# A change to a kernel

A Trainium2 kernel in raw Bass. Each change is traced through the code before it is run; then its result is given, and at the end why.

## The inputs

From the reference program:

~~~python
D_MODEL = 1024
BATCH = 1
SEQ = 256
DEPTH = 1
M_HEADS = 4
M_HEAD_DIM = 128
M_WIDTH = M_HEADS * M_HEAD_DIM
M_CONV = 4
M_CHUNK = 64
A_HEADS = 8
A_HEAD_DIM = 64
A_WIDTH = A_HEADS * A_HEAD_DIM
MOBA_BLOCK = 256
MOBA_TOPK = 3
Q_BLOCK = 64
ROPE_THETA = 10000.0
D_FF = ((8 * D_MODEL + 3 * 256 - 1) // (3 * 256)) * 256
N_MOD = 6
IN_SPLITS = (M_WIDTH, M_WIDTH, M_WIDTH, M_WIDTH, M_HEADS, M_HEADS, A_WIDTH, A_WIDTH, A_WIDTH, D_MODEL, D_MODEL)
D_IN = 4 * M_WIDTH + 2 * M_HEADS + 3 * A_WIDTH + 2 * D_MODEL
F_GATE_OFFSET = 4 * M_WIDTH + M_HEADS
RMS_EPS = 1e-6
POOL_WINDOWS = (2, 4, 8, 16)
N_POOL_GROUPS = len(POOL_WINDOWS)
POOL_GROUP_DIM = D_MODEL // 8
POOL_WIDTH = N_POOL_GROUPS * POOL_GROUP_DIM
SSD_WIDTH = D_MODEL
SSD_HEAD_DIM = 64
SSD_HEADS = SSD_WIDTH // SSD_HEAD_DIM
SSD_GROUPS = 2
HEADS_PER_GROUP = SSD_HEADS // SSD_GROUPS
SSD_STATE = 128
SSD_CONV = 4
SSD_CHUNK = 128
CONV_DIM = SSD_WIDTH + 2 * SSD_GROUPS * SSD_STATE
PEER_HEADS = 8
D_KEY = 256
def setup_inputs(seed=0):
    out = dict(first_inputs(seed))
    for name, value in second_inputs(seed + 1).items():
        if name != "x":
            out[name + "_2"] = value
    return out
def setup_inputs(seed=0):
    import zlib
    import numpy as np
    out = dict(_drawn_inputs(seed))
    spreads = {}
    factors = {'ada_b': 2.704,
     'norm1_g': 8.0,
     'norm2_g': 7.099,
     'conv_b': 64.0,
     'm_norm_g': 8.0,
     'norm_mix_2': 6.003,
     'norm_ffn_2': 22.064,
     'pool_b_2': 8.0,
     'pool_scale_2': 3.61,
     'conv_b_2': 21.836,
     'd_skip_2': 200.0,
     'ssd_norm_2': 36.118,
     'norm_final_2': 25.711}
    for name, (base, spread) in spreads.items():
        noise = np.random.default_rng([zlib.crc32(name.encode()), seed]).standard_normal(out[name].shape)
        drawn = base * np.exp(spread * noise) if base else spread * noise
        out[name] = jnp.asarray(drawn.astype(out[name].dtype))
    for name, factor in factors.items():
        out[name] = (out[name] * factor).astype(out[name].dtype)
    return out
~~~

## The kernel

This version passes the check below. Parts that the changes do not touch are left out, as marked.

~~~python
from contextlib import ExitStack, contextmanager
import concourse.bass as bass
from concourse import mybir
F32 = mybir.dt.float32
F32R = mybir.dt.float32r
I32 = mybir.dt.int32
U32 = mybir.dt.uint32
ALU = mybir.AluOpType
ACT = mybir.ActivationFunctionType
AX = mybir.AxisListType
P = 128
T = 256
NT = T // P
D = 1024
KC = D // P
MH, MD = 4, 128
# ... lines 17 to 22 left out
POOLS = (2, 4, 8, 16)
NPOOL = len(POOLS)
XBC = 12
MIXC = NPOOL + KC
Z2_Z, Z2_POOL = XBC, XBC + KC
QH, NK, TOPK = 8, 128, 16
EPS = 1e-6
# ... lines 30 to 39 left out
for _name, _width in (
    ("ada_b", 48), ("norm1", 8), ("norm2", 8), ("normf", 8), ("b_feat", Z_N), ("conv_w", 32), ("conv_b", 8),
    ("m_norm", 4), ("ada_b2", 48), ("norm_mix", 8), ("norm_ffn", 8), ("norm_final", 8), ("pool_b", 4),
    ("pool_scale", 4), ("conv_w2", 48), ("conv_b2", 12), ("d_skip", 8), ("ssd_norm", 8), ("b_i", 1), ("b_f", 1),
    ("dt_bias", 1), ("a_log", 1), ("inv_freq", 32),
):
    COLS[_name] = (sum(w for _, w in COLS.values()), _width)
NCOLS = sum(w for _, w in COLS.values())
STREAM = (("gates", 1), ("tok", 16), ("feat", 28), ("proj", 8), ("wout", 8), ("gateup", 44), ("down", 22),
          ("dt", 1), ("win2", 24), ("wout2", 12), ("query", 16), ("expert_down", 128), ("expert_up", 128))
UNITS = sum(n for _, n in STREAM)
# ... lines 51 to 57 stand in the diff
          ("xs_tok", 4), ("cb", 2), ("ssd", 8), ("pool", 4), ("wout2", 4), ("scores", 16), ("picksT", 3))
BANKS = 4
DVE_LOWERS = 128
DVE_FIRST = 61
DVE_LAST = 127
# ... lines 63 to 65 left out
def starts(stages):
    at, n = {}, 0
    for name, count in stages:
        at[name] = n
        n += count
    return at
A_AT, D_AT = starts(RING_A), starts(RING_D)
BESIDE_Z = {8: ("qkT", 0), 9: ("qkT", 2), 10: ("qkT", 4), 11: ("qkT", 6), 17: ("probsT", 0), 18: ("probsT", 2),
            19: ("probsT", 4), 20: ("probsT", 6), 21: ("attn", 0), 22: ("attn", 2)}
MIXER_BANKS = {}
for _u in range(2 * MH, Z_N):
    MIXER_BANKS["z", _u] = A_AT["mixers"] + len(MIXER_BANKS)
# ... lines 78 to 84 left out
class Count:
    def __init__(self):
        self.n = 0
        self.loop = None
    def value(self, back=0):
        return self.n - back if self.loop is None else self.loop + (self.n - back)
@contextmanager
def repeat(eng, times, per):
    before = {c: c.n for c in per}
# ... lines 94 to 100 left out
class Own:
    def __init__(self, eng, sem):
        self.eng, self.sem, self.count = eng, sem, Count()
    def __call__(self, ins):
        ins.then_inc(self.sem, 1)
        self.count.n += 1
        self.eng.wait_ge(self.sem, self.count.value())
class Fill:
    def __init__(self, pe, psum, ready, drained):
        self.pe, self.psum, self.ready, self.drained, self.count = pe, psum, ready, drained, Count()
    def bank(self):
        n = self.count.n
        self.count.n += 1
        assert n >= BANKS or self.count.loop is None
        if n >= BANKS:
            self.pe.wait_ge(self.drained, self.count.value(BANKS))
        return self.psum[:, n % BANKS, :]
    def full(self, ins):
        ins.then_inc(self.ready, 1)
class Empty:
    def __init__(self, eng, psum, ready, drained):
        self.eng, self.psum, self.ready, self.drained, self.count = eng, psum, ready, drained, Count()
    def bank(self):
        n = self.count.n
        self.count.n += 1
        self.eng.wait_ge(self.ready, self.count.value())
        return self.psum[:, n % BANKS, :]
    def free(self, ins, settle=False):
        ins.then_inc(self.drained, 1)
        if settle:
            self.eng.wait_ge(self.drained, self.count.value())
def two_mixers_program(nc, x, c, c_2, pos, cols_in, bias_tok, pool_w, keys, ada, ada2, gates, tok, feat, proj,
                       wout, gateup, down, dt, win2, wout2, query, expert_down, expert_up, out):
    with ExitStack() as ctx:
        def sb(name, shape, dt=F32):
            return ctx.enter_context(nc.sbuf_tensor(name, shape, dt))
        sems = {}
        def sem(name):
            if name not in sems:
                sems[name] = ctx.enter_context(nc.semaphore(name))
            return sems[name]
        psA = ctx.enter_context(nc.psum_tensor("psA", [P, BANKS, 512], F32))
# ... lines 143 to 148 left out
        RAW, HI, LO, X_AT, M_AT, H_AT, ARENA = 0, 4096, 6144, 8192, 10240, 12288, 16384
# ... lines 150 to 152 left out
        xT = at_place("xT", X_AT, KC * T)[:, :].rearrange("p (k t) -> p k t", t=T)
        mT = at_place("mT", M_AT, KC * T)[:, :].rearrange("p (k t) -> p k t", t=T)
# ... lines 155 to 158 left out
        ident = sb("ident", [P, P])
        ones = sb("ones", [P, P])
# ... lines 161 to 163 left out
        mods = sb("mods", [P, 2, 48])
        scale_cols = sb("scale_cols", [P, 2, KC])
        eps = sb("eps", [P, 1])
        late = sb("late", [P, 2304])
        taken = [0]
        def part(tensor, at, *shape):
            n = 1
            for s in shape:
                n *= s
            v = tensor[:, at:at + n]
            names = "abcd"[:len(shape)]
            if len(shape) > 1:
                v = v.rearrange(f"p ({' '.join(names)}) -> p {' '.join(names)}",
                                **{k: s for k, s in zip(names[1:], shape[1:])})
            return v
# ... lines 179 to 194 left out
        xn = temp(KC, T)
# ... lines 196 to 218 left out
        after = ADA_SLOTS * D + 2 * D
# ... lines 220 to 224 left out
        mixT = part(arena, at, MIXC, T)
# ... lines 226 to 232 left out
        xn2 = part(arena, at, KC, T)
# ... lines 234 to 247 left out
        mix_hi, mix_lo = split_in("mix", ADA_SLOTS * D + 4096, MIXC)
# ... lines 249 to 255 left out
        U = arena[:, :].rearrange("p (e t) -> p e t", t=T)
# ... lines 257 to 259 left out
        small = part(late, 2048, 256)
        m_cols = part(small, 0, 2, MH, NT)
        mx = part(small, 16, 16)
        nmx = part(small, 32, 16)
        sums = part(small, 48, 16)
        rsums = part(small, 64, 16)
# ... lines 266 to 274 stand in the diff
        iota_k = rms[:, P:2 * P]
        top_v = part(late, 0, NT * QH, TOPK)
        pick_a = part(late, 256, NT * QH, TOPK)
        pick_b = part(late, 512, NT * QH, TOPK)
        idx = part(late, 768, NT * QH, 2, TOPK)
# ... lines 280 to 287 left out
        pick_ab = part(rinv, 0, NT * QH, TOPK).bitcast(U32)
        pick_u = part(mask_st, 0, NT * QH, TOPK).bitcast(U32)
        GROUPS = 2
# ... lines 291 to 293 left out
        def col(name, j=0, n=1, parts=P):
            a, w = COLS[name]
            assert j + n <= w
            return cols[0:parts, a + j:a + j + n]
# ... lines 298 to 302 left out
        a_ready, a_drained = sem("a_ready"), sem("a_drained")
        d_ready, d_drained = sem("d_ready"), sem("d_drained")
        block = ctx.enter_context(nc.Block())
        @block.sync
        def _(sp):
            sp.dma_start(cols[:, :], cols_in[:, :]).then_inc(sem("cols_in"), 16)
            sp.dma_start(c_row[:, 0, :], c.broadcast_to([P, D])).then_inc(sem("c_in"), 16)
            units, adas = Count(), Count()
            def load(src):
                n = units.n
                units.n += 1
                if n >= SLOTS:
                    v = 2 * (n - SLOTS) + 2
                    sp.wait_ge(lo_ready, v if units.loop is None else units.loop * 2 + v)
                sp.dma_start(raw[:, n % SLOTS * 1024:(n % SLOTS + 1) * 1024], src).then_inc(raw_full[n % SLOTS], 16)
            def load_ada(src):
# ... lines 319 to 322 left out
                sp.dma_start(ada_ring[:, n % ADA_SLOTS, :], src).then_inc(ada_full[n % ADA_SLOTS], 16)
# ... lines 324 to 334 left out
            sp.dma_start(xT[:, :, :], x[:, :, :]).then_inc(sem("x_in"), 16)
# ... lines 336 to 344 left out
            sp.dma_start(c_row[:, 1, :], c_2.broadcast_to([P, D])).then_inc(sem("c_in"), 16)
# ... lines 346 to 367 left out
            sp.wait_ge(d_drained, D_AT["down"] + 4)
# ... lines 369 to 377 left out
            sp.wait_ge(sem("y_ready"), KC)
            sp.dma_start(out[:, :, :], mT[:, :, :]).then_inc(sem("out_stored"), 16)
            sp.wait_ge(sem("out_stored"), 16)
        @block.gpsimd
        def _(pool):
# ... lines 383 to 392 left out
            nc.gpsimd.memset(ones[:, :], 1.0).then_inc(sem("consts"), 1)
# ... lines 394 to 411 left out
        def _(act):
            A = Empty(act, psA, a_ready, a_drained)
# ... lines 414 to 418 left out
            halves = Count()
# ... lines 420 to 422 left out
            def split_half():
# ... lines 424 to 427 left out
                if n % 2 == 0:
                    at = 16 * (n // 8 + 1)
                    act.wait_ge(raw_full[n // 2 % SLOTS], at if halves.loop is None else halves.loop * 2 + at)
                nc.scalar.copy(w_hi[:, n % SLOTS * HALF:(n % SLOTS + 1) * HALF],
                               raw[:, n % 8 * HALF:(n % 8 + 1) * HALF]).then_inc(hi_ready, 1)
# ... lines 433 to 449 stand in the diff
                    nc.scalar.activation(h_hi[:, j, :], sq[:, j, :], ACT.Identity, bias=shifts[:, j:j + 1],
                                         scale=1.0).then_inc(sem("h_hi"), 1)
# ... lines 452 to 458 stand in the diff
                nc.scalar.activation(r_e[0:n, :], r_abs[0:n, :], ACT.Exp, scale=-1.0).then_inc(sem("row_exp"), 1)
                if k == 0:
                    split(1)
                act.wait_ge(sem("row_u"), k + 1)
# ... lines 463 to 468 left out
            nc.scalar.activation(r_e[0:MH, :], r_t[0:MH, :], ACT.Exp, scale=-1.0).then_inc(sem("exp_m"), 1)
# ... lines 470 to 476 left out
            for j in range(2 * MH):
# ... lines 478 to 481 left out
                nc.scalar.activation(b[:, T:2 * T], b[:, 0:T], ACT.Identity,
                                     bias=col("b_feat", j)).then_inc(sem("qk_biased"), 1)
            def m_silu(first):
                for j in range(first, first + 4):
                    act.wait_ge(d_drained, D_AT["qk"] + j + 1)
                    nc.scalar.activation(convT[:, j, :], convT[:, j, :], ACT.Silu,
                                         bias=col("conv_b", j)).then_inc(sem("m_qk"), 1)
            def softmax_exp(first):
                act.wait_ge(sem("nmx"), first // 4 + 1)
                for h in range(first, first + 2):
                    for t in range(NT):
                        p = probs[:, h, 0:P] if t == 0 else probs[:, h, P:3 * P]
                        k = h * NT + t
                        nc.scalar.activation(p, p, ACT.Exp, bias=nmx[:, k:k + 1], scale=AD ** -0.5,
                                             accum_out=sums[:, k:k + 1]).then_inc(sem("exps"), 1)
            def m_decay_exp(first):
                for h in range(first, first + 2):
                    act.wait_ge(sem("m_args"), h + 1)
                    for t in range(NT):
                        a = mw[:, h, 0:T] if t == 0 else mw[:, h, T:3 * P]
                        nc.scalar.activation(a, a, ACT.Exp, bias=m_cols[:, 0, h, t:t + 1]).then_inc(sem("m_w"), 1)
            def z_sigmoid(a, b):
                act.wait_ge(a_drained, MIXER_BANKS["z", b - 1] + 1)
                nc.scalar.activation(zT[:, a:b, :], zT[:, a:b, :], ACT.Sigmoid).then_inc(sem("sig_ready"), 1)
            def m_root():
                act.wait_ge(sem("m_ms"), 1)
                nc.scalar.activation(m_stat[:, 3, :], m_stat[:, 2, :], ACT.Sqrt, bias=eps[:, 0:1],
                                     scale=1.0 / MD).then_inc(sem("m_rms"), 1)
            def upper_y(j):
                nc.scalar.copy(y_hi[:, j, :], ymT[:, j, :] if j < MH else yaT[:, j - MH, :]).then_inc(sem("y_hi"), 1)
            beside = {10: lambda: m_silu(0), 11: lambda: m_silu(4), 12: lambda: softmax_exp(0),
# ... lines 513 to 515 left out
            for u in range(8, Z_N):
                split_half()
                A.free(nc.scalar.activation(zT[:, u, :], A.bank()[:, 0:T], ACT.Identity,
                                            bias=col("b_feat", u)))
                if u in BESIDE_Z:
                    step, first = BESIDE_Z[u]
                    for j in range(first, first + 2):
# ... lines 523 to 527 left out
                        else:
                            A.free(nc.scalar.copy(yaT[:, j, :], b[:, 0:T]))
                if u in beside:
                    beside[u]()
                if u == 24:
                    act.wait_ge(a_drained, MIXER_BANKS["attn", 3] + 1)
# ... lines 534 to 536 left out
            for j in range(MH):
                act.wait_ge(d_drained, D_AT["ymT"] + j + 1)
# ... lines 539 to 541 left out
            def upper_m(j):
                act.wait_ge(sem("merged"), j + 1)
                nc.scalar.copy(h_hi[:, j, :], mT[:, j, :]).then_inc(sem("m_hi"), 1)
            for j in range(KC):
                split(1)
                if j >= 1:
                    upper_m(j - 1)
# ... lines 549 to 555 stand in the diff
            def gate(j):
                split(2)
                A.free(nc.scalar.activation(fT[:, j, :], A.bank()[:, 0:T], ACT.Silu))
            next_stage()
            for j in range(2):
                gate(j)
            f_upper(0)
            with repeat(act, 5, {A.count: 4, halves: 16}) as i:
# ... lines 564 to 567 left out
            for at, n, src in ((0, T, mask_st[:, :]), (T, P, mask_st[:, 0:P])):
                nc.scalar.copy(mask_r[:, at:at + n], src).then_inc(sem("decay_consts"), 1)
            nc.scalar.copy(ident_r, ident[:, :]).then_inc(sem("decay_consts"), 1)
            for at in (0, P, 2 * P):
                nc.scalar.copy(u_rows[0:LOW_ROWS + SH, at:at + P],
                               mask_st[0:LOW_ROWS + SH, P:T]).then_inc(sem("decay_consts"), 1)
            next_stage()
# ... lines 575 to 582 stand in the diff
            nc.scalar.activation(a_col[0:SH, 0:1], col("a_log", parts=SH), ACT.Exp).then_inc(sem("a_exp"), 1)
            log1p_exp(1)
            def xbc_silu(j):
                act.wait_ge(d_drained, D_AT["xbc"] + j + 1)
                nc.scalar.activation(xbcT[:, j, :], xbcT[:, j, :], ACT.Silu,
                                     bias=col("conv_b2", j)).then_inc(sem("xbc"), 1)
# ... lines 589 to 598 left out
            for j in range(KC):
                if j < KC - 1:
                    split(1)
                A.free(nc.scalar.activation(z2T[:, Z2_Z + j, :], A.bank()[:, 0:T], ACT.Silu))
# ... lines 603 to 605 left out
            act.wait_ge(d_drained, D_AT["dt_cols"] + 1)
            for h in range(SH):
                if h % 2 == 0 and h // 2 < NPOOL:
                    A.free(nc.scalar.copy(z2T[:, Z2_POOL + h // 2, :], A.bank()[:, 0:T]))
                if h >= 4:
                    act.wait_ge(d_ready, D_AT["ssd"] + (h - 4) // 2 + 1)
                b = A.bank()
                nc.scalar.activation(ssd_w[:, h % 4, 0:T], b[:, 0:T], ACT.Exp, bias=s_cols[:, 0, 0, h:h + 1])
                A.free(nc.scalar.activation(ssd_w[:, h % 4, T:3 * P], b[:, T:3 * P], ACT.Exp,
                                            bias=s_cols[:, 0, 1, h:h + 1]))
                if h % 2 == 1 and h // 2 < NPOOL:
                    split(1)
            def upper_mix(j):
                nc.scalar.copy(mix_hi[:, j, :], mixT[:, j, :]).then_inc(sem("mix_hi"), 1)
            def upper_pool():
# ... lines 621 to 627 stand in the diff
                act.wait_ge(sem("ssd_normed"), j - NPOOL + 1)
                upper_mix(j)
# ... lines 630 to 636 stand in the diff
                b = A.bank()
                if j >= 4:
                    act.wait_ge(d_ready, D_AT["scores"] + j - 4 + 1)
                A.free(nc.scalar.copy(xn2[:, j % 4, :], b[:, 0:T]))
            act.wait_ge(d_drained, D_AT["scores"] + 2 * QH)
            next_stage()
            def activate(dst):
                split(1)
                A.free(nc.scalar.activation(dst, A.bank()[:, 0:T], ACT.Gelu))
            with repeat(act, EARLY // 4, {A.count: 4, halves: 8}) as i:
                for j in range(4):
                    activate(U[:, i * 4 + j, :])
                    nc.scalar.copy(U[:, i * 4 + (j + P - LATE), :], ones[:, :].unsqueeze(1).broadcast_to([P, 2, P]))
            with repeat(act, 2, {A.count: 4, halves: 8}) as i:
                for j in range(4):
                    activate(U[:, i * 4 + (j + EARLY), :])
            act.wait_ge(sem("gate_args"), 1)
            nc.scalar.activation(picked[:, 2, :], picked[:, 2, :], ACT.Exp).then_inc(sem("gate_exp"), 1)
            with repeat(act, (P - LATE - EARLY) // 4 - 2, {A.count: 4, halves: 8}) as i:
# ... lines 656 to 658 left out
            for j in range(P - LATE + EARLY, P, 2):
                nc.scalar.copy(arena[:, j * T:(j + 2) * T],
                               ones[:, :].unsqueeze(1).broadcast_to([P, 4, P])).then_inc(sem("last_ones"), 1)
# ... lines 662 to 665 left out
            with repeat(act, LATE // 4, {A.count: 4, halves: 8}):
                for j in range(4):
                    activate_late()
            def u_upper(j, slot):
                nc.scalar.copy(u_hi[:, slot, :], U[:, j, :]).then_inc(sem("u_hi"), 1)
# ... lines 671 to 675 left out
            act.wait_ge(a_drained, A_AT["experts"] + P)
            u_upper(0, 0)
            u_upper(1, 1)
            with repeat(act, (P - 4) // 4, {halves: 8}) as i:
                for j in range(4):
                    next_expert(i * 4 + (2 + j), (2 + j) % 4)
            for j in range(P - 2, P):
                next_expert(j, j % 4)
# ... lines 684 to 695 stand in the diff
            dve.wait_ge(sem("cols_in"), 16)
            ada_n = Count()
            def ada_block(which, j):
                n = ada_n.n
                ada_n.n += 1
                s = n % ADA_SLOTS
                at = 16 * (n // ADA_SLOTS + 1)
                dve.wait_ge(ada_full[s], at if ada_n.loop is None else ada_n.loop * 4 + at)
                V.scalar_tensor_tensor(out=ada_ring[:, s, :], in0=ada_ring[:, s, :], scalar=1.0,
                                       in1=c_row[:, which, :], op0=ALU.mult, op1=ALU.mult,
                                       accum_out=mods[:, which, bass.ds(j, 1)]).then_inc(ada_used, 1)
            lows = Count()
# ... lines 708 to 714 left out
                                    ALU.subtract).then_inc(lo_ready, 1)
            def ada_bias(which, lo, hi, bias, blocks):
                dve.wait_ge(ada_used, blocks)
                own(V.tensor_tensor(mods[:, which, lo * KC:hi * KC], mods[:, which, lo * KC:hi * KC],
                                    col(bias, lo * KC, (hi - lo) * KC), ALU.add))
# ... lines 720 to 739 stand in the diff
                        dve.wait_ge(sem("h_hi"), norm_modulated.n)
# ... lines 741 to 746 stand in the diff
            dve.wait_ge(sem("c_act"), 1)
# ... lines 748 to 754 stand in the diff
            gains(0, 0, 1, "norm1")
            norm_modulated("ssq1", xn, scale_cols[:, 0, :], mods[:, 0, 0:KC])
            own(V.memset(r_s[0:SH, :], 0.0))
            b = Dr.bank()
            V.tensor_scalar(r_i[0:MH, :], b[0:MH, 0:T], col("b_i", parts=MH), None, ALU.add)
            Dr.free(V.tensor_scalar(r_f[0:MH, :], b[32:32 + MH, 0:T], col("b_f", parts=MH), None, ALU.add),
                    settle=True)
            def log1p_exp(k, n, beside=None):
# ... lines 763 to 765 left out
                V.tensor_scalar(r_u[0:n, :], r_e[0:n, :], 1.0, None, ALU.add).then_inc(sem("row_u"), 1)
                if beside:
                    beside()
                dve.wait_ge(sem("row_u"), k + 1)
                own(V.tensor_scalar(r_t[0:n, :], r_u[0:n, :], -1.0, None, ALU.add))
                own(V.tensor_tensor(r_t[0:n, :], r_e[0:n, :], r_t[0:n, :], ALU.subtract))
                own(V.reciprocal(r_abs[0:n, :], r_u[0:n, :]))
# ... lines 773 to 782 left out
            V.tensor_tensor(r_t[R, :], r_abs[R, :], r_u[R, :], ALU.add).then_inc(sem("m_rows"), 1)
# ... lines 784 to 812 left out
            for t in range(NT):
# ... lines 814 to 821 left out
                V.tensor_tensor(halves[:, 1, :, :], turn[:, 0, 1, :, :], turn[:, 1, 0, :, :],
                                ALU.add).then_inc(sem("roped"), 1)
# ... lines 824 to 830 left out
            def conv_pair(j, dst, weights, at, biased=None):
# ... lines 832 to 838 left out
                for back in range(CONV):
                    for k in range(2):
# ... lines 841 to 843 left out
                        else:
                            dve.wait_ge(own.sem, own.count.value(1 if back < CONV - 1 else 1 - k))
                            ins = V.scalar_tensor_tensor(out=dst[:, j + k, back:T], in0=banks[k][:, 0:T - back],
# ... lines 847 to 860 left out
            dve.sem_inc(sem("m_cols"), 1)
# ... lines 862 to 873 left out
            for h in range(MH):
# ... lines 875 to 877 left out
                dve.sem_inc(sem("m_args"), 1)
# ... lines 879 to 903 left out
            dve.sem_inc(sem("m_ms"), 1)
# ... lines 905 to 913 left out
            dve.wait_ge(d_drained, D_AT["ymT"] + MH)
# ... lines 915 to 921 left out
            for j in range(KC):
                Dr.free(V.tensor_tensor(mT[:, j, :], Dr.bank()[:, 0:T], zT[:, Z_GA + j, :], ALU.mult))
                Dr.free(V.tensor_tensor(xn[:, j, :], Dr.bank()[:, 0:T], zT[:, Z_GB + j, :], ALU.mult), settle=True)
                V.tensor_tensor(mT[:, j, :], mT[:, j, :], xn[:, j, :], ALU.add).then_inc(sem("merged"), 1)
# ... lines 926 to 930 left out
            def residual(j, bank, gate_col):
                return V.scalar_tensor_tensor(out=xT[:, j, :], in0=bank, scalar=gate_col[:, j:j + 1],
                                              in1=xT[:, j, :], op0=ALU.mult, op1=ALU.add)
            def residual_all(gate_col):
                for k in range(BANKS):
                    b = Dr.bank()
                    residual(2 * k, b[:, 0:T], gate_col)
                    Dr.free(residual(2 * k + 1, b[:, T:2 * T], gate_col), settle=True)
            for j in range(KC):
                if j == 4:
                    ada_bias(0, 3, 5, "ada_b", 40)
                    gains(0, 1, 4, "norm2")
                Dr.free(residual(j, Dr.bank()[:, 0:T], mods[:, 0, 2 * KC:3 * KC]), settle=True)
                if j == KC - 2:
                    lows.n = 2 * DVE_FIRST
                    dve.wait_ge(lo_ready, lows.n)
# ... lines 947 to 952 stand in the diff
            def up_chunk(j, behind=True):
                b = Dr.bank()
                dve.wait_ge(a_drained, j + (A_AT["gate"] + 1))
                Dr.free(V.tensor_tensor(fT[:, j, :], b[:, 0:T], fT[:, j, :], ALU.mult))
# ... lines 957 to 967 left out
            V.tensor_tensor(picks_r, ident[:, 0:SH], ident[:, LOW_ROWS:LOW_ROWS + SH],
                            ALU.add).then_inc(sem("decay_consts"), 1)
            for j in range(20):
                if j < 18:
                    ada_block(*((0, j + 40) if j < 8 else (1, j + 22)))
# ... lines 973 to 985 stand in the diff
                    settle=True)
            log1p_exp(1, SH, lambda: conv_pair(0, xbcT, "conv_w2", 0))
            own(V.scalar_tensor_tensor(out=r_i[S, :], in0=r_f[S, :], scalar=0.0, in1=r_l[S, :],
                                       op0=ALU.max, op1=ALU.add))
# ... lines 990 to 992 left out
            V.tensor_tensor_scan(r_u[S, :], r_t[S, :], r_s[S, :], 0.0, ALU.add, ALU.add).then_inc(sem("dt_rows"), 1)
# ... lines 994 to 1002 left out
            own(V.tensor_tensor_scan(inv_t[:, 1, :], inv_t[:, 0, :], inv_t[:, 0, :], 0.0, ALU.add, ALU.max))
# ... lines 1004 to 1018 left out
            def ssd_weights(j):
                g = j // (KC // SG)
                dve.wait_ge(a_drained, decay_bank(2 * j + 1) + 1)
# ... lines 1022 to 1024 left out
            def ssd_out(j):
                Dr.free(V.scalar_tensor_tensor(out=mixT[:, NPOOL + j, :], in0=xbcT[:, j, :], scalar=col("d_skip", j),
                                               in1=Dr.bank()[:, 0:T], op0=ALU.mult, op1=ALU.add), settle=True)
                V.tensor_tensor(mixT[:, NPOOL + j, :], mixT[:, NPOOL + j, :], z2T[:, Z2_Z + j, :],
                                ALU.mult).then_inc(sem("ssd_y"), 1)
            bufs = [pool_a, pool_b]
            def pool_sums(g):
                if g == 0:
                    dve.wait_ge(a_drained, pool_bank(NPOOL - 1) + 1)
# ... lines 1034 to 1055 left out
            for g in range(NPOOL):
                Dr.free(V.tensor_scalar(mixT[:, g, :], Dr.bank()[:, 0:T], col("pool_b", g), col("pool_scale", g),
                                        ALU.add, ALU.mult))
            def lower_mix(j):
                dve.wait_ge(sem("mix_hi"), j + 1)
# ... lines 1061 to 1074 stand in the diff
                Dr.free(V.tensor_copy(scores[:, :, j, :], Dr.bank()[:, 0:NT * NK].rearrange("p (t n) -> p t n", t=NT)),
                        settle=j == 2 * QH - 1)
                if j % 2 == 0:
                    ada_block(1, j // 2 + 40)
            ada_bias(1, 5, 6, "ada_b2", 96)
            own(V.tensor_tensor_scan(iota_k, ones[:, :], mask_ts[:, 0:P], -1.0, ALU.add, ALU.max))
            def step(fn):
                for t in range(NT):
                    dve.wait_ge(own.sem, own.count.value(1))
                    dve.sem_inc(sem("top_steps"), 1)
                    fn(t).then_inc(own.sem, 1)
                    own.count.n += 1
            def top16(vals, ids, src, spare):
                step(lambda t: V.max(vals(t)[:, 0:8], src(t)))
                step(lambda t: V.max_index(ids(t)[:, 0:8], vals(t)[:, 0:8], src(t)))
                step(lambda t: V.match_replace(spare(t), vals(t)[:, 0:8], src(t), LOWEST))
# ... lines 1091 to 1093 left out
            with repeat(dve, QH, {own.count: NT * 20}) as h:
# ... lines 1095 to 1106 left out
            dve.wait_ge(own.sem, own.count.value())
# ... lines 1108 to 1130 left out
            def one_hots(t):
# ... lines 1132 to 1135 left out
                first, second = hot[:, n % GROUPS, 0, :, :], hot[:, n % GROUPS, 1, :, :]
# ... lines 1137 to 1150 left out
            def multiply_late(j):
# ... lines 1152 to 1155 left out
                V.tensor_tensor(U[:, j, :], b[:, T:2 * T], U[:, j, :], ALU.mult).then_inc(a_drained, 1)
                dve.wait_ge(a_drained, late_n.value() + (A_AT["experts"] + P - LATE))
            one_hots(0)
            dve.wait_ge(a_drained, A_AT["experts"] + P - LATE)
# ... lines 1160 to 1176 left out
            def u_lower(j, slot, n):
                dve.wait_ge(sem("u_hi"), n)
                lower(u_lo[:, slot, :], U[:, j, :], u_hi[:, slot, :], "u_lo")
# ... lines 1180 to 1189 left out
            for h in range(2):
                dve.wait_ge(sem("y_banks"), 2 * h + 2)
                V.tensor_copy(y_tok[:, 1, h * HALF:(h + 1) * HALF], psA[:, 2 * h + 1, :]).then_inc(sem("y_second"), 1)
            for k in range(BANKS):
                dve.wait_ge(sem("y_turned"), k + 1)
# ... lines 1195 to 1202 stand in the diff
            Dr = Fill(pe, psD, d_ready, d_drained)
            mm = nc.tensor.matmul
            halves = Count()
            norms = Count()
            def half():
# ... lines 1208 to 1215 left out
            def stage_ends():
                pe.drain().then_inc(half_used, 1)
            def product(o, w, m, start, stop, opens=False):
                first = mm(o, w[0], m[0], start=start, stop=False, skip_group_check=True)
                if opens:
# ... lines 1221 to 1234 stand in the diff
                        pe.wait_ge(*ready(first + k))
                    done = product(b[:, 0:T], [part_[:, k * P:(k + 1) * P] for part_ in w],
                                   [part_[:, first + k, :] for part_ in rhs],
                                   start=first + k == 0, stop=last and k == 3, opens=k == 0)
                return done
            def unit(R, rhs, ready=None, beside=None):
                b = R.bank()
                for h in range(2):
                    done = half_blocks(b, half(), rhs, 4 * h, h == 1, ready)
                    if h == 1:
                        R.full(done)
                    if beside:
                        beside(h)
            def columns(R, n, rhs, second=None, ends=True, ready=None):
                per = 4 if second is None else 8
                turns, rest = divmod(n, per)
                def body(count, ready=None):
                    for j in range(count):
                        unit(R if second is None or j % 2 == 0 else second, rhs, ready if j == 0 else None)
                if R.count.n < BANKS or ready:
# ... lines 1255 to 1275 left out
            def row_blocks(n, rhs, ready, behind_first=None):
                banks = [Dr.bank() for _ in range(BANKS)]
                def one(k, first=False, last=False):
                    pe.wait_ge(*ready(k))
# ... lines 1280 to 1324 left out
            def attn_scores(h):
                pe.wait_ge(a_drained, MIXER_BANKS["qkT", 2 * (h // 2) + 1] + 1)
# ... lines 1327 to 1347 left out
            def attn_out(pr):
                b = A.bank()
                for z in range(2):
                    h = 2 * pr + z
                    pe.wait_ge(a_drained, MIXER_BANKS["probsT", h] + 1)
# ... lines 1353 to 1358 left out
            def m_out(h):
                pe.wait_ge(d_drained, D_AT["m_scores"] + h + 1)
# ... lines 1361 to 1374 left out
            for u in range(8, Z_N):
# ... lines 1376 to 1378 left out
                if u in BESIDE_Z:
                    step, first = BESIDE_Z[u]
                    for j in range(2):
                        in_ring_a[step](first + j)
                if u in in_ring_d:
                    step, first = in_ring_d[u]
                    for j in range(2):
                        step(first + j)
            stage_ends()
            with repeat(pe, 2, {halves: 8, Dr.count: 8}):
                for _ in range(8):
                    b = Dr.bank()
                    y = [part_[:, _ % 2 * 4:_ % 2 * 4 + 4, :] for part_ in (y_hi, y_lo)]
                    ready = (lambda k: (sem("y_lo"), 4 + k + 1)) if _ == 0 else None
                    Dr.full(half_blocks(b, half(), y, 0, True, ready))
            stage_ends()
            columns(Dr, 8, h_parts, ready=lambda k: (sem("m_lo"), k + 1))
# ... lines 1396 to 1403 stand in the diff
            def dt_cols():
                pe.wait_ge(sem("dt_rows"), 1)
                b = Dr.bank()
                for k, src in ((0, r_u), (1, r_i)):
                    for t in range(NT):
                        at = (k * NT + t) * SH
                        last = nc.tensor.transpose(b[:, at:at + SH], src[0:SH, t * P:(t + 1) * P],
                                                   ident[0:SH, 0:SH])
                Dr.full(last)
            def turn_xs(j):
# ... lines 1414 to 1416 left out
                for k in range(4):
                    last = nc.tensor.transpose(b[:, k * P:(k + 1) * P], xbcT[:, side * 4 + k, t * P:(t + 1) * P],
                                               ident[:, :])
                Dr.full(last)
# ... lines 1421 to 1433 left out
            def ssd_decay(h):
# ... lines 1435 to 1439 left out
            def ssd_pair(j):
                pe.wait_ge(sem("ssd_w"), j + 1)
                b = Dr.bank()
                for z in range(2):
# ... lines 1444 to 1446 left out
                    mm(o[:, 0:T], xs_tok[:, 0, h * SP:(h + 1) * SP], w[:, 0:T], start=True, stop=False,
                       skip_group_check=True)
                    last = mm(o[:, P:T], xs_tok[:, 1, h * SP:(h + 1) * SP], w[:, T:3 * P], start=False, stop=True,
                              skip_group_check=True)
                Dr.full(last)
            pe.wait_ge(sem("decay_consts"), 7)
            pe.wait_ge(sem("u_lower"), 2)
            for j in range(KC + 1):
                if j < NPOOL:
                    unit(A, h_parts)
                    if j == NPOOL - 1:
                        stage_ends()
# ... lines 1459 to 1464 stand in the diff
            for g in range(NPOOL):
                pe.wait_ge(sem("pooled"), g + 1)
                b = Dr.bank()
                Dr.full(mm(b[:, 0:T], pool_wt[:, g, :], (pool_b, pool_a)[g % 2][:, g, 16:PADDED],
                           start=True, stop=True))
            row_blocks(MIXC, (mix_hi, mix_lo), lambda k: (sem("mix_lo"), k + 1), lambda: ssq(xn2))
            ssq(xn2)
            pe.wait_ge(sem("keys_in"), 16)
            def key_scores(j):
                pe.wait_ge(a_drained, A_AT["query"] + j + 1)
                b = Dr.bank()
                for t in range(NT):
                    last = mm(b[:, t * NK:(t + 1) * NK], xn2[:, j % 4, t * P:(t + 1) * P], keysT[:, j, :],
                              start=True, stop=True)
                Dr.full(last)
# ... lines 1480 to 1494 left out
            def spread(_):
# ... lines 1496 to 1502 left out
                pe.wait_ge(sem("one_hots"), at if groups.loop is None else groups.loop * (GROUP + 1) + at)
# ... lines 1504 to 1515 left out
            pe.wait_ge(a_drained, A_AT["experts"] + P)
# ... lines 1517 to 1542 left out
def kernel(**inputs):
# ... lines 1544 to 1555 left out
        for src, to in at:
# ... lines 1557 to 1567 left out
    down = a["expert_down_2"][0].reshape(P, P, KC, P)
    down = np.ascontiguousarray(down.transpose(1, 3, 2, 0)).reshape(P, P, D)
# ... lines 1570 to 1585 left out
    for name, (at, width) in COLS.items():
# ... lines 1587 to 1619 left out
~~~

## The check

Each version is built for the chip and then run in the instruction-level simulator with its race detector on. The run must end, and the outputs must be finite and agree with the reference within bounds. A version can fail by a data race, a semaphore race, a deadlock, NaN or inf, wrong values, a read of memory that it has not written, or a refusal by the build. The simulator fills memory that was never written with NaN and refuses most reads of bytes that still belong to an earlier tile.

## Change 1, to the kernel above

~~~diff
--- before.py
+++ after.py
@@ -51,7 +51,7 @@
 SLOTS = 4
 HALF = 512
 RING_A = (("ssq1", 1), ("mixers", 40), ("ssq2", 1), ("gate", 22),
-          ("ssqf", 1), ("ssq_mix", 1), ("win2_z", 8), ("ssd_decay", 20), ("ssq_ssd", 1), ("ssq_ffn", 1), ("query", 16),
+          ("ssq_both", 1), ("win2_z", 8), ("ssd_decay", 20), ("x_scale", 1), ("ssq_ssd", 1), ("ssq_ffn", 1), ("query", 16),
           ("experts", 128), ("ssq_final", 1))
 RING_D = (("gates", 1), ("tok", 8), ("qk", 8), ("gate_cols", 1), ("attn_scores", 8), ("m_decay", 4), ("m_scores", 4),
           ("m_out", 4), ("ymT", 4), ("proj", 16), ("wout", 8), ("up", 22), ("down", 4), ("dt", 1), ("xbc", 12), ("dt_cols", 1),
@@ -266,9 +266,15 @@
         m_stat = part(small, 80, 5, NT * MH)
         s_cols = part(small, 128, 2, NT, SH)
         a_col = part(small, 192, 2)
+        both_w = part(small, 208, KC, 2)
+        roots = part(small, 224, 2, NT)
+        inverses = part(small, 228, 2, NT)
+        eps_both = part(small, 232, 1)
         posf = part(small, 200, 2)
         rinv = sb("rinv", [P, T])
         rms = sb("rms", [P, T])
+        inv_diag = rms[:, :].rearrange("p (t n) -> p t n", t=NT)
+        x_diag = rinv[:, :].rearrange("p (t n) -> p t n", t=NT)
         pos_i = sb("pos_i", [P, NT], I32)
         scores = part(arena, 28672, NT, 2 * QH, NK)
         eq = part(arena, 28672, TOPK, NT * QH, TOPK)
@@ -433,17 +439,27 @@
             def split(n_units=1):
                 for _ in range(2 * n_units):
                     split_half()
-            def root(src, sq, width, ready, beside=None):
+            def squares(src, sq, ready):
                 for k in range(KC // 2):
                     act.wait_ge(*ready(k))
-                    nc.scalar.activation(sq[:, 2 * k:2 * k + 2, :], src[:, 2 * k:2 * k + 2, :],
-                                         ACT.Square).then_inc(sem("sq_ready"), 1)
-                if beside:
-                    beside()
-                b = A.bank()
-                A.free(nc.scalar.activation(rms[:, :], b[:, 0:T], ACT.Sqrt, bias=eps[:, 0:1], scale=1.0 / width))
-            def norm_modulated(sq, shifts, ready):
-                root(xT[:, :, :], sq, D, ready)
+                    nc.scalar.activation(sq[:, 2 * k:2 * k + 2, :], src[:, 2 * k:2 * k + 2, :], ACT.Square,
+                                         scale=D ** -0.5).then_inc(sem("sq_ready"), 1)
+            def roots_of(name):
+                A.count.n += 1
+                act.wait_ge(a_ready, A_AT[name] + 1)
+                b = psA[:, A_AT[name] % BANKS, :]
+                if name == "ssq_both":
+                    sums = b[:, 0:2 * NT].rearrange("p (t c) -> p c t", c=2)
+                    nc.scalar.activation(roots[:, 0, :], sums[:, 0, :], ACT.Sqrt,
+                                         bias=eps[:, 0:1]).then_inc(sem("x_roots"), 1)
+                    nc.scalar.activation(roots[:, 1, :], sums[:, 1, :], ACT.Sqrt,
+                                         bias=eps_both).then_inc(sem("roots"), 1)
+                else:
+                    nc.scalar.activation(roots[:, 0, :], b[:, 0:NT], ACT.Sqrt,
+                                         bias=eps[:, 0:1]).then_inc(sem("roots"), 1)
+            def norm_modulated(name, sq, shifts, ready):
+                squares(xT[:, :, :], sq, ready)
+                roots_of(name)
                 for j in range(KC):
                     norm_modulated.n += 1
                     act.wait_ge(sem("xn_ready"), norm_modulated.n)
@@ -452,7 +468,7 @@
             norm_modulated.n = 0
             split(1)
             act.wait_ge(sem("eps_set"), 1)
-            norm_modulated(xn, mods[:, 0, 0:KC], lambda k: (sem("x_in"), 16))
+            norm_modulated("ssq1", xn, mods[:, 0, 0:KC], lambda k: (sem("x_in"), 16))
             def log1p_exp(k):
                 n = MH if k == 0 else SH
                 act.wait_ge(sem("row_abs"), k + 1)
@@ -549,7 +565,7 @@
             upper_m(KC - 1)
             next_stage()
             split(8)
-            norm_modulated(xn, mods[:, 0, 3 * KC:4 * KC], lambda k: (d_drained, D_AT["wout"] + 2 * k + 2))
+            norm_modulated("ssq2", xn, mods[:, 0, 3 * KC:4 * KC], lambda k: (d_drained, D_AT["wout"] + 2 * k + 2))
             def f_upper(j):
                 act.wait_ge(d_drained, j + (D_AT["up"] + 1))
                 nc.scalar.copy(f_hi[:, j, :], fT[:, j, :]).then_inc(sem("f_hi"), 1)
@@ -575,8 +591,7 @@
             with repeat(act, 5, {halves: 8}):
                 split(4)
             split(2)
-            root(xT[:, :, :], xn2, D, lambda k: (d_drained, D_AT["down"] + k + 1))
-            norm_modulated(xn2, mods[:, 1, 0:KC], lambda k: (sem("x_normed"), 2 * k + 2))
+            norm_modulated("ssq_both", xn2, mods[:, 1, 0:KC], lambda k: (d_drained, D_AT["down"] + k + 1))
             next_stage()
             split(1)
             next_stage()
@@ -621,7 +636,10 @@
                 for j in range(NPOOL):
                     act.wait_ge(d_drained, D_AT["pool"] + j + 1)
                     upper_mix(j)
-            root(mixT[:, NPOOL:MIXC, :], xn2, D, lambda k: (sem("ssd_y"), 2 * k + 2), upper_pool)
+            A.count.n += 1
+            squares(mixT[:, NPOOL:MIXC, :], xn2, lambda k: (sem("ssd_y"), 2 * k + 2))
+            upper_pool()
+            roots_of("ssq_ssd")
             next_stage()
             split(2)
             for j in range(NPOOL, MIXC):
@@ -630,7 +648,7 @@
                 if j in (5, 7, 9):
                     split(1)
             split(7)
-            norm_modulated(xn2, mods[:, 1, 3 * KC:4 * KC], lambda k: (d_drained, D_AT["wout2"] + k + 1))
+            norm_modulated("ssq_ffn", xn2, mods[:, 1, 3 * KC:4 * KC], lambda k: (d_drained, D_AT["wout2"] + k + 1))
             next_stage()
             for j in range(2 * QH):
                 split(1)
@@ -684,12 +702,14 @@
             for h in range(2):
                 act.wait_ge(sem("y_banks"), 2 * h + 1)
                 nc.scalar.copy(y_tok[:, 0, h * HALF:(h + 1) * HALF], psA[:, 2 * h, :]).then_inc(sem("y_first"), 1)
-            root(xT[:, :, :], U[:, 0:KC, :], D, lambda k: (sem("x_final"), k + 1))
+            squares(xT[:, :, :], U[:, 0:KC, :], lambda k: (sem("x_final"), k + 1))
+            roots_of("ssq_final")
         @block.vector
         def _(dve):
             Dr = Empty(dve, psD, d_ready, d_drained)
             own = Own(dve, sem("dve_own"))
             V = nc.vector
+            own(V.memset(eps_both, EPS * EPS))
             V.memset(eps[:, :], EPS).then_inc(sem("eps_set"), 1)
             own(V.memset(v_ext[:, :, :, MD:MD + 1], 1.0))
             dve.wait_ge(sem("consts"), 1)
@@ -720,20 +740,31 @@
             def gains(which, k, vec, name):
                 own(V.scalar_tensor_tensor(out=scale_cols[:, k, :], in0=mods[:, which, vec * KC:(vec + 1) * KC],
                                            scalar=1.0, in1=col(name, 0, KC), op0=ALU.add, op1=ALU.mult))
+            norms = Count()
+            def diagonal(dst, root_cols, inverse_cols, signal):
+                own(V.reciprocal(inverse_cols, root_cols))
+                for t in range(NT):
+                    V.tensor_scalar(dst[:, t, :], ident[:, :], inverse_cols[:, t:t + 1], None,
+                                    ALU.mult).then_inc(sem(signal), 1)
             def inverse_root(name):
-                dve.wait_ge(a_drained, A_AT[name] + 1)
-                own(V.reciprocal(rinv[:, :], rms[:, :]))
-            def scaled(dst, src, gain, signal):
+                which = 1 if name == "ssq_both" else 0
+                norms.n += 1
+                dve.wait_ge(sem("roots"), norms.n)
+                diagonal(inv_diag, roots[:, which, :], inverses[:, which, :], "inv_diag")
+                dve.wait_ge(sem("inv_rows"), norms.n)
+                return psA[:, A_AT[name] % BANKS, T:2 * T]
+            def scaled(dst, src, gain, inverse, signal, first=0):
                 for j in range(KC):
                     V.scalar_tensor_tensor(out=dst[:, j, :], in0=src[:, j, :], scalar=gain[:, j:j + 1],
-                                           in1=rinv[:, :], op0=ALU.mult, op1=ALU.mult).then_inc(sem(signal), 1)
+                                           in1=inverse, op0=ALU.mult, op1=ALU.mult).then_inc(sem(signal), 1)
+                dve.wait_ge(sem(signal), first + KC)
+                dve.sem_inc(a_drained, 1)
             def norm_modulated(name, xn_, gain, shift):
-                if name != "ssq1":
-                    inverse_root(name)
+                inverse = inverse_root(name) if name != "ssq1" else inverse_1
                 for j in range(KC + 1):
                     if j < KC:
                         V.scalar_tensor_tensor(out=xn_[:, j, :], in0=xT[:, j, :], scalar=gain[:, j:j + 1],
-                                               in1=rinv[:, :], op0=ALU.mult,
+                                               in1=inverse, op0=ALU.mult,
                                                op1=ALU.mult).then_inc(sem("xn_ready"), 1)
                     if j >= 1:
                         norm_modulated.n += 1
@@ -741,6 +772,7 @@
                         V.scalar_tensor_tensor(out=h_lo[:, j - 1, :], in0=xn_[:, j - 1, :],
                                                scalar=shift[:, j - 1:j], in1=h_hi[:, j - 1, :].bitcast(F32),
                                                op0=ALU.add, op1=ALU.subtract).then_inc(sem("h_lo"), 1)
+                dve.sem_inc(a_drained, 1)
             norm_modulated.n = 0
             def lower(dst, src, upper, signal):
                 V.tensor_tensor(dst, src, upper.bitcast(F32), ALU.subtract).then_inc(sem(signal), 1)
@@ -748,7 +780,7 @@
             with repeat(dve, 3, {ada_n: 4}) as i:
                 for j in range(4):
                     ada_block(0, i * 4 + j)
-            inverse_root("ssq1")
+            inverse_1 = inverse_root("ssq1")
             for j in range(12, 16):
                 ada_block(0, j)
             ada_bias(0, 0, 2, "ada_b", 16)
@@ -947,6 +979,10 @@
                     lower_weights()
             lower_weights()
             norm_modulated("ssq2", xn, scale_cols[:, 1, :], mods[:, 0, 3 * KC:4 * KC])
+            both = both_w.rearrange("p k c -> p c k")
+            own(V.memset(both[:, 0, :], 1.0))
+            own(V.tensor_tensor(both[:, 1, :], col("normf", 0, KC), col("normf", 0, KC), ALU.mult))
+            V.tensor_scalar(both[:, 1, :], both[:, 1, :], EPS, None, ALU.add).then_inc(sem("both_w"), 1)
             def f_lower(j):
                 dve.wait_ge(sem("f_hi"), j + 1)
                 lower(f_lo[:, j, :], fT[:, j, :], f_hi[:, j, :], "f_lo")
@@ -973,13 +1009,13 @@
                 lower_weights()
             ada_bias(0, 5, 6, "ada_b", 78)
             ada_bias(1, 0, 5, "ada_b2", 88)
+            gains(1, 0, 1, "norm_mix")
+            own(V.tensor_tensor(scale_cols[:, 0, :], scale_cols[:, 0, :], col("normf", 0, KC), ALU.mult))
+            gains(1, 1, 4, "norm_ffn")
             residual_all(mods[:, 0, 5 * KC:6 * KC])
-            inverse_root("ssqf")
-            scaled(xT, xT, col("normf", 0, KC), "x_normed")
-            dve.wait_ge(sem("x_normed"), KC)
-            gains(1, 0, 1, "norm_mix")
-            norm_modulated("ssq_mix", xn2, scale_cols[:, 0, :], mods[:, 1, 0:KC])
-            gains(1, 1, 4, "norm_ffn")
+            norm_modulated("ssq_both", xn2, scale_cols[:, 0, :], mods[:, 1, 0:KC])
+            dve.wait_ge(sem("x_roots"), 1)
+            diagonal(x_diag, roots[:, 0, :], inverses[:, 0, :], "x_diag")
             S = slice(0, SH)
             own(V.memset(r_s[S, :], 0.0))
             Dr.free(V.tensor_scalar(r_f[S, :], Dr.bank()[S, 0:T], col("dt_bias", parts=SH), None, ALU.add),
@@ -1061,14 +1097,18 @@
                 lower(mix_lo[:, j, :], mixT[:, j, :], mix_hi[:, j, :], "mix_lo")
             for j in range(NPOOL):
                 lower_mix(j)
-            inverse_root("ssq_ssd")
+            inverse = inverse_root("ssq_ssd")
             for j in range(KC + 1):
                 if j < KC:
                     y = mixT[:, NPOOL + j, :]
-                    V.scalar_tensor_tensor(out=y, in0=y, scalar=col("ssd_norm", j), in1=rinv[:, :], op0=ALU.mult,
+                    V.scalar_tensor_tensor(out=y, in0=y, scalar=col("ssd_norm", j), in1=inverse, op0=ALU.mult,
                                            op1=ALU.mult).then_inc(sem("ssd_normed"), 1)
                 if j >= 1:
                     lower_mix(NPOOL + j - 1)
+            dve.wait_ge(sem("ssd_normed"), KC)
+            dve.sem_inc(a_drained, 1)
+            dve.wait_ge(a_ready, A_AT["x_scale"] + 1)
+            scaled(xT, xT, col("normf", 0, KC), psA[:, A_AT["x_scale"] % BANKS, 0:T], "x_normed")
             residual_all(mods[:, 1, 2 * KC:3 * KC])
             norm_modulated("ssq_ffn", xn2, scale_cols[:, 1, :], mods[:, 1, 3 * KC:4 * KC])
             for j in range(2 * QH):
@@ -1195,8 +1235,7 @@
                 b = psD[:, k, :]
                 residual(2 * k, b[:, 0:T], mods[:, 1, 5 * KC:6 * KC])
                 residual(2 * k + 1, b[:, T:2 * T], mods[:, 1, 5 * KC:6 * KC]).then_inc(sem("x_final"), 1)
-            inverse_root("ssq_final")
-            scaled(mT, xT, col("norm_final", 0, KC), "y_ready")
+            scaled(mT, xT, col("norm_final", 0, KC), inverse_root("ssq_final"), "y_ready")
         @block.tensor
         def _(pe):
             A = Fill(pe, psA, a_ready, a_drained)
@@ -1221,14 +1260,25 @@
                     begun(first)
                 mm(o, w[0], m[1], start=False, stop=False, skip_group_check=True)
                 return mm(o, w[1], m[0], start=False, stop=stop, skip_group_check=True)
-            def ssq(src):
+            def inverse_rows(o, diag, signal, n):
+                for t in range(NT):
+                    pe.wait_ge(sem(signal), n + t + 1)
+                    last = mm(o[:, t * P:(t + 1) * P], ones[:, :], diag[:, t, :], start=True, stop=True)
+                return last
+            def ssq(src, weights=None):
                 b = A.bank()
+                n = 1 if weights is None else 2
                 for j in range(KC):
                     if j % 2 == 0:
                         norms.n += 1
                         pe.wait_ge(sem("sq_ready"), norms.n)
-                    last = mm(b[:, 0:T], ones[:, :], src[:, j, :], start=j == 0, stop=j == KC - 1)
+                    for t in range(NT):
+                        last = mm(b[:, t * n:(t + 1) * n], src[:, j, t * P:(t + 1) * P],
+                                  ones[:, 0:1] if weights is None else weights[:, j, :],
+                                  start=j == 0 and t == 0, stop=j == KC - 1, skip_group_check=True)
                 A.full(last)
+                inverse_rows(b[:, T:2 * T], inv_diag, "inv_diag",
+                             NT * (norms.n // (KC // 2) - 1)).then_inc(sem("inv_rows"), 1)
             def half_blocks(b, w, rhs, first, last, ready=None):
                 for k in range(4):
                     if ready is not None:
@@ -1396,8 +1446,8 @@
             ssq(xn)
             columns(A, 44, h_parts, Dr, ready=lambda k: (sem("h_lo"), KC + k + 1))
             row_blocks(FC, (f_hi, f_lo), lambda k: (sem("f_lo"), k + 1))
-            ssq(xn2)
-            ssq(xn2)
+            pe.wait_ge(sem("both_w"), 1)
+            ssq(xn2, both_w)
             unit(Dr, h_parts, lambda k: (sem("h_lo"), 2 * KC + k + 1))
             stage_ends()
             columns(Dr, XBC, h_parts, ends=False)
@@ -1459,6 +1509,8 @@
                 if j < KC:
                     ssd_decay(2 * j)
                     ssd_decay(2 * j + 1)
+                if j == KC - 1:
+                    A.full(inverse_rows(A.bank(), x_diag, "x_diag", 0))
                 if j >= 1:
                     ssd_pair(j - 1)
             pe.wait_ge(sem("pool_w_in"), 16)
~~~

### Trace

1. Hunks, in order.
- RING_A: `ssqf` and `ssq_mix` merge into `ssq_both`, and `x_scale` is added after `ssd_decay`.
- `small`: `both_w`, `roots`, `inverses` and `eps_both` are new. `inv_diag` takes `rms`, `x_diag` takes `rinv`.
- ACT: `root` becomes `squares` plus `roots_of`. `A.free` on these banks is gone.
- ACT call sites are renamed, and one count is skipped for `x_scale`.
- DVE: `eps_both` memset; `diagonal`, `inverse_root`, `scaled`, `norm_modulated` now end in `dve.sem_inc(a_drained, 1)`; `both_w` built; `gains` moved; `x_diag` built; `xT` scaled later.
- PE: `ssq` puts tokens on partitions, `inverse_rows` follows it, and `x_scale` is filled at j = 7.

2. Ring indices. Totals match, since two entries of 1 go and two come. ssq1 0, mixers 1–40, ssq2 41, gate 42–63, ssq_both 64, win2_z 65–72, ssd_decay 73–92, x_scale 93, ssq_ssd 94, ssq_ffn 95, query 96–111, experts 112–239, ssq_final 240. On PE, j = 7 issues the last two decays, then `A.bank()` as 93. On ACT, `A.count.n += 1` skips 93 and `roots_of` takes 94. The indices agree.

3. Space in `small`. `s_cols` 128–191, `a_col` 192–193, `posf` 200–201, `both_w` 208–223, `roots` 224–227, `inverses` 228–231, `eps_both` 232. The limit is 256 and nothing printed overlaps. Whether a hidden name lies over `late` 2048 onward, or over `rinv` between ssq_both and x_scale, is not shown.

4. Algebra of the merged norm. With r² = mean(x²)+eps, mean((xg/r)²)+eps = (mean(x²(g²+eps)) + eps²)/r². `both_w` column 1 is g²+EPS, the bias is EPS·EPS, and `scale_cols` is multiplied by `normf`. `scale=D ** -0.5` inside Square supplies the mean. `xT` is later scaled by 1/r and `normf` before the residual is added. Values agree.

5. PE operands. In `ssq`, the stationary `src[:, j, t*P:...]` gives 128 token rows and the moving operand has 1 or 2 columns. `start` is set only at j = 0, t = 0. Could t = 1 accumulate stale data? The Trainium skill's PSUM page says the first start clears bits over the whole bank, so column t = 1 overwrites on first touch. `inverse_rows` computes ones.T @ diag, giving each token's inverse on every partition. Its starts clear bits beside finished sums, not their data. Fine.

6. Bank access. PE's `inverse_rows` writes columns T:2T of the bank ACT reads the sums from. PE waits `inv_diag`, which DVE raises after `dve.wait_ge(sem("roots"), norms.n)`, and ACT's x_roots read precedes the roots read on its FIFO queue. DVE reads PSUM only after `inv_rows`. Each `scalar_tensor_tensor` has one PSUM tensor input. Closed.

7. Signal counts. `sq_ready` gains 4 per norm. The diag bases are NT*(norms.n//4 − 1) = 0, 2, 4, 6, 8, 10, matching two increments per `diagonal`. `roots` and `inv_rows` go 1 to 6. `x_diag` is waited at 1 and 2. All match.

8. First reads. `eps_both` is written under `own` before `eps_set`, which ACT awaits. `both_w` is waited by PE at 1. `ident` is now read by DVE at ssq1; DVE waited on consts ≥ 1, and the lines that write `ident` are left out.

9. Deadlock. At j = 7 PE waits `x_diag`, which DVE issues before its dt work. ssq_ssd: DVE lowers four pool blocks, then waits `roots`, which needs `ssq` behind the first row block; the body of `row_blocks` is left out. No cycle is printed.

10. `a_drained` now has two writers. Formerly ACT freed the norm banks; now DVE does, while ACT frees the following ones. Is each DVE increment ordered with ACT's next?
- ssq1: ACT's first mixers free comes after `act.wait_ge(sem("row_abs"), 1)`, apparently raised by DVE later than its `sem_inc`. Ordered, as far as the printed lines show.
- ssq_both: ACT waits `row_abs` 2 in `log1p_exp(1)` before win2_z. Ordered in the same way.
- ssq_ssd and x_scale: both are DVE increments, and ACT next frees after `xn_ready`. Ordered. DVE raises 94 for ssq_ssd before x_scale's 95, but PE reaches bank 97 only after h_lo of the ffn norm, by which time both are done.

11. ssq2. DVE ends with the eighth `h_lo` and then `sem_inc`. That `h_lo` completion releases PE to gate 0, and ACT's Silu then raises `a_drained`. Nothing printed makes ACT wait for the `sem_inc`. PE's wait for bank 45 is `a_drained >= 42`; before it PE runs gate 1 and 2, whose lower halves DVE appears to make after the norm (DVE_FIRST = 61), so that wait is probably ordered. `up_chunk(0)` waits 43 on DVE itself. Nothing printed orders the two increments with each other.

12. ssq_ffn. Is there a lower half from DVE here? Query units lie beyond DVE_LAST = 127, so another engine lowers them. PE needs only `h_lo` = 32. Query 0's bank needs 93, query 1's 94, query 2's 95. Query 3's needs 96: either DVE's `sem_inc` for index 95, or ACT's free of query 0, brings 95 to 96. `scores` banks wait for older `d_drained` until score 4, so they order nothing. The `h_lo` signal does not carry the later `sem_inc`.

13. Does step 12 corrupt data? The inverse reads finished before the last `h_hi` wait, and a late DVE increment only makes `key_scores(j)` wait. Bytes stay right; the doubt is whether the increment meeting the wait is determined. Elsewhere the code guards a change of writer: `dve.wait_ge(lo_ready, lows.n)` and `dve.wait_ge(a_drained, A_AT["experts"] + P - LATE)`. Here no such wait stands.

14. Weighing. Values, spaces, banks and counts close on the printed lines. What remains is the mixed `a_drained` increments of ssq2 and ssq_ffn, against waits of 96 and 97. Since the check includes semaphore races, the forecast is that it will be reported; a pass remains possible if the detector accepts the nearly immediate `sem_inc` order.

Verdict before the run: it fails with a semaphore race (chance of passing: 42 in 100).

### Result

The version passed the check. It also gave the right result on a Trainium2 chip.

## Why change 1 passed

A near version failed with a data race:

~~~text
PsumBankConflict: PSUM bank conflict (core 0): PE WRITE(psA) and the earlier Activation READ(psA) both use PSUM bank 0, partitions 0-31, and nothing orders them: the earlier instruction is Activation instruction #447 and engine PE is only synchronized with Activation instructions through #446.
Prior Instruction I-2045 : ACT Activation out=[dt.float32@late_set+2272:[[2304, 128], [1, 2]]] in=[dt.float32@psA_set:[[2048, 128], [2, 2]], dt.float32@eps_set:[[1, 128], [1, 1]], 1, 0] func=ActivationFunctionType.Sqrt  update:S[x_roots]++1
[cut]
~~~

From that version to this one:

~~~diff
--- before.py
+++ after.py
@@ -451,8 +451,8 @@
                 if name == "ssq_both":
                     sums = b[:, 0:2 * NT].rearrange("p (t c) -> p c t", c=2)
+                    nc.scalar.activation(roots[:, 0, :], sums[:, 0, :], ACT.Sqrt,
+                                         bias=eps[:, 0:1]).then_inc(sem("x_roots"), 1)
                     nc.scalar.activation(roots[:, 1, :], sums[:, 1, :], ACT.Sqrt,
                                          bias=eps_both).then_inc(sem("roots"), 1)
-                    nc.scalar.activation(roots[:, 0, :], sums[:, 0, :], ACT.Sqrt,
-                                         bias=eps[:, 0:1]).then_inc(sem("x_roots"), 1)
                 else:
                     nc.scalar.activation(roots[:, 0, :], b[:, 0:NT], ACT.Sqrt,
@@ -1276,5 +1276,5 @@
                         last = mm(b[:, t * n:(t + 1) * n], src[:, j, t * P:(t + 1) * P],
                                   ones[:, 0:1] if weights is None else weights[:, j, :],
-                                  start=j == 0, stop=j == KC - 1, skip_group_check=True)
+                                  start=j == 0 and t == 0, stop=j == KC - 1, skip_group_check=True)
                 A.full(last)
                 inverse_rows(b[:, T:2 * T], inv_diag, "inv_diag",
~~~

The riskiest place is bank 0, where `ssq_both` (ring index 64) lands. ACT reads its sums twice, then PE writes the inverse rows into columns `T:2T` of the same bank. PE does not wait directly on these ACT reads: `inverse_rows` waits `inv_diag`, which DVE raises after `dve.wait_ge(sem("roots"), norms.n)`. So the one increment of `roots` must cover both ACT reads. It does, because the read carrying `x_roots` is issued first and the read carrying `roots` second; the PSUM page says ScalarE's queue is strict FIFO.

The near version issued them the other way round. Its message names the uncovered read: it updates `x_roots`, writes `late_set+2272` (2048 + 224, `roots[:, 0, :]`), and is Activation #447, while PE is synchronized only through #446, the read that carried `roots`. The columns are disjoint, but the rule, from the PSUM page and the message alike, goes by bank and 32-partition quadrant: a PE write and an ACT read there must be ordered.

The sums hold too: `start=j == 0 and t == 0` clears the bank's bits once, so no later start drops a partial sum. The merged norm keeps both epsilons, through `EPS` in `both_w` and `EPS * EPS` in the bias. The simulator run and the chip run both passed.

The trace in hindsight. Step 14's forecast went wrong; the counts in steps 11 and 12 hold, and so does step 13's finding that a late increment only delays PE. Step 1 misread the diff in one place: of the four functions it lists, only `scaled` and `norm_modulated` end in `dve.sem_inc(a_drained, 1)`, while `diagonal` and `inverse_root` raise no `a_drained`. Step 10's "now has two writers" is also loose, since `multiply_late` on DVE already raised `a_drained` before the change. Step 6 had already closed the deciding access with "ACT's x_roots read precedes the roots read on its FIFO queue", yet step 14 let the mixed `a_drained` increments outweigh it. It was assumed that two engines raising one semaphore near a wait would be reported. The run reported nothing; the printed lines do not show by which ordering the checker accepted it.

The bytes are safe if the query units, whose lines are left out, wait for `h_lo` as the printed users of `h_parts` right behind a norm do. PE then finishes query 0 only after `h_lo` reaches 32, and each `h_lo` follows `xn_ready` and `h_hi`, so every DVE read of the `ssq_ffn` bank has finished before query 3 takes that bank. A late DVE increment can only make PE wait, as step 13 itself found. In step 11, `up_chunk(0)` waits 43 on DVE after DVE's own `sem_inc`, so that wait cannot be met without gate 0's free. The counts 42, 93 to 97 and the bases 0 to 10 recount correctly.

To carry over. When several reads of a PSUM bank are released through one semaphore, check that the increment rides on the last of them in that engine's FIFO order, on a later compute instruction or explicit drain of that engine, or behind such a drain or a wait that covers them, even if the next writer uses other columns. When a bank's release moves to another engine, check whether the reads are already ordered by another wait before forecasting a data race, and which increments can meet each wait before forecasting a semaphore race.
